# A change to a kernel

A Trainium2 kernel in raw Bass. Each change is traced through the code before it is run; then its result is given, and at the end why.

## The inputs

From the reference program:

~~~python
D_MODEL = 1024
BATCH = 1
SEQ = 256
DEPTH = 2
DEC_BATCH = 8
DEC_SEQ = 1
PAST_LEN = 2048
PAGE_SIZE = 128
D_INNER = D_MODEL
SSM_HEAD_DIM = 64
SSM_HEADS = D_INNER // SSM_HEAD_DIM
SSM_GROUPS = 2
SSM_HPG = SSM_HEADS // SSM_GROUPS
D_STATE = 128
CONV_WIDTH = 4
CONV_DIM = D_INNER + 2 * SSM_GROUPS * D_STATE
SSD_CHUNK = 128
MLA_HEADS = 8
QK_NOPE = 64
QK_ROPE = 32
V_HEAD = 64
Q_LORA = 384
KV_LORA = 256
ROPE_THETA = 10000.0
Q_BLOCK = 128
ATTN_SCALE = (QK_NOPE + QK_ROPE) ** -0.5
PEER_HEADS = 8
N_KEYS = 128
N_EXPERTS = N_KEYS * N_KEYS
PEER_D_KEY = 256
PEER_TOPK = 16
PEER_BLOCK = 128
EPS = 1e-6
_SIZES = (D_MODEL, D_MODEL, D_INNER, CONV_DIM, SSM_HEADS, Q_LORA, KV_LORA, QK_ROPE)
IN_DIM = sum(_SIZES)
SPLIT_POINTS = tuple(int(s) for s in np.cumsum(_SIZES)[:-1])
kernel_name = "hybrid_ssd_mla_peer_step"
~~~

The reference program's inputs, by name, type and shape:

~~~text
x_prompt: float32 [1, 256, 1024]
x_sample: float32 [8, 1, 1024]
cache_latent: float32 [2, 160, 128, 256]
cache_krope: float32 [2, 160, 128, 32]
state_ssm: float32 [2, 8, 2, 8, 64, 128]
state_conv: float32 [2, 8, 3, 1536]
page_table: int32 [8, 16]
norm_mix: float32 [2, 1024]
w_in: float32 [2, 1024, 5296]
b_gate: float32 [2, 2048]
conv_w: float32 [2, 4, 1536]
conv_b: float32 [2, 1536]
dt_bias: float32 [2, 16]
a_log: float32 [2, 16]
d_skip: float32 [2, 16]
ssm_norm: float32 [2, 1024]
w_ssm_proj: float32 [2, 1024, 1024]
q_norm: float32 [2, 384]
w_qb: float32 [2, 384, 768]
kv_norm: float32 [2, 256]
w_kvb: float32 [2, 256, 1024]
w_mla_proj: float32 [2, 512, 1024]
w_out: float32 [2, 1024, 1024]
norm_ffn: float32 [2, 1024]
peer_wq: float32 [2, 1024, 2048]
peer_keys: float32 [2, 8, 2, 128, 128]
peer_u: float32 [2, 16384, 1024]
peer_v: float32 [2, 16384, 1024]
norm_final: float32 [1024]
~~~

## The kernel

This version passes the check below. Parts that the changes do not touch are left out, as marked.

~~~python
from contextlib import ExitStack
import numpy as np
import concourse.bass as bass
from concourse import mybir
ALU = mybir.AluOpType
ACT = mybir.ActivationFunctionType
AX = mybir.AxisListType
F32 = mybir.dt.float32
I32 = mybir.dt.int32
U32 = mybir.dt.uint32
D_MODEL, SEQ, DEPTH, SAMPLES = 1024, 256, 2, 8
TOKENS = SEQ + SAMPLES
HEADS, GROUPS, HEAD_DIM, D_STATE, CONV = 16, 2, 64, 128, 4
CONV_DIM = D_MODEL + 2 * GROUPS * D_STATE
A_HEADS, NOPE, ROPE, V_HEAD, Q_LORA, KV_LORA = 8, 64, 32, 64, 384, 256
# ... lines 16 to 18 left out
P_HEADS, N_KEYS, TOPK = 8, 128, 16
# ... lines 20 to 22 left out
P = 128
TILES = [(0, P), (P, P), (SEQ, SAMPLES)]
DC = D_MODEL // P
C_DT = 3 * D_MODEL + CONV_DIM
IN_DIM = C_DT + HEADS + Q_LORA + KV_LORA + ROPE
BLOCK = 256
GATE_A, GATE_B, Z_COL, XBC = 0, D_MODEL, 2 * D_MODEL, 3 * D_MODEL
TAIL = [(0, 272), (272, 256), (528, 160)]
# ... lines 31 to 34 left out
CONV_OUT = CONV_ROW - PAD
S_COL = PAD + SEQ
CC = CONV_DIM // P
# ... lines 38 to 46 left out
UNITS = [(t, hh) for t in range(2) for hh in range(P_HEADS)] + [(2, 0)]
# ... lines 48 to 55 left out
def projection_steps():
# ... lines 57 to 59 left out
    for hh in range(2, P_HEADS):
        begun = TOPK * (hh - 2) - (2 if hh == P_HEADS - 1 else 0)
        at = (2, 6, 10) if hh > 2 else (11, 12, 14)
# ... lines 63 to 65 left out
    for hh, begun in ((0, LATE_HEADS), (1, LATE_HEADS + 8)):
# ... lines 67 to 69 left out
    for half in range(2):
# ... lines 71 to 73 left out
SCORED = [(0, (0,)), (1, (0,))] + [(hh, (0, 1)) for hh in range(2, P_HEADS)] + [(0, (1,)), (1, (1,))]
SCORES_AT = {(hh, t): n + 1 for n, (hh, tiles) in enumerate(SCORED) for t in tiles}
# ... lines 76 to 97 stand in the diff
PLACES = 3
CONSTS = {}
def constants():
# ... lines 101 to 115 left out
    half = ROPE // 2
# ... lines 117 to 122 left out
    at = 0
# ... lines 124 to 130 left out
        self.eng, self.full, self.free, self.banks = eng, full, free, banks
        self.n, self.base = 0, 0
    def fill(self, ahead=0):
        self.eng.wait_ge(self.free, self.base + self.n + ahead + 1)
        return self.banks[(self.n + ahead) % 4]
    def filled(self, ins):
        ins.then_inc(self.full, 1)
        self.n += 1
    def all_emptied(self):
        self.eng.wait_ge(self.free, self.base + self.n + 4)
    def read(self, ahead=0):
        self.eng.wait_ge(self.full, self.base + self.n + ahead + 1)
        return self.banks[(self.n + ahead) % 4]
    def emptied(self, ins, wait=False, banks=1):
        ins.then_inc(self.free, banks)
        self.n += banks
        if wait:
            self.eng.wait_ge(self.free, self.base + self.n + 4)
# ... lines 149 to 156 left out
        self.eng, self.sem, self.n, self.base = eng, sem, 0, 0
# ... lines 158 to 162 left out
        self.base, self.per, self.at = i * per, per, self.n
# ... lines 164 to 167 left out
def cut(names, offset=0):
    out = {}
    for name, size in names:
        out[name] = (offset, offset + size)
        offset += size
    return out, offset
ARENA_SSD, A1 = cut([
# ... lines 175 to 178 left out
def share(table, name, first, size):
    table[name] = (first, first + size)
    return first + size
share(ARENA_SSD, "el", ARENA_SSD["sig"][0], 2048)
share(ARENA_SSD, "rawt", ARENA_SSD["xdt"][0], CONV_DIM)
share(ARENA_SSD, "hs", 640, 1024)
# ... lines 185 to 191 stand in the diff
E1 = share(ARENA_SSD, "xde", W1, 1024)
# ... lines 193 to 219 stand in the diff
def build(nc, layers, a, out):
    (o_yp, o_ys, o_latp, o_krp, o_ssmp, o_convp, o_lats, o_krs, o_ssms, o_convs) = out
    a = dict(a, next_norm=a["norms"][1:DEPTH + 1, :])
    with ExitStack() as ctx:
        def sb(name, cols, dt=F32):
            return ctx.enter_context(nc.sbuf_tensor(name, [P, cols], dt))
        sems = {}
        def sem(name):
            if name not in sems:
                sems[name] = ctx.enter_context(nc.semaphore(name))
            return sems[name]
# ... lines 231 to 235 left out
        def of_layer(name, l):
            ap = a[name]
            rest = "bcdef"[: len(ap.shape) - 1]
            s = ap[bass.ds(l, 1)] if len(ap.shape) == 1 else ap[(bass.ds(l, 1),) + (slice(None),) * len(rest)]
            return s.rearrange(f"a {' '.join(rest)} -> (a {rest[0]}) {' '.join(rest[1:])}")
        consts = sb("consts", CONST_ARRAY.shape[1])
        cst = lambda name: consts[:, CONSTS[name][0]:CONSTS[name][1]]
        ident, triu, ones = cst("ident"), cst("triu"), cst("ones")
# ... lines 244 to 247 left out
        h = hbuf[:, :].rearrange("p (t d) -> p t d", t=3)
# ... lines 249 to 255 stand in the diff
        latents, lat_cols = cut([("lat", 3 * KV_LORA), ("kpe", 3 * ROPE), ("latt", 2 * TOKENS), ("kpet", TOKENS), ("cqt", 3 * TOKENS)])
        latroom = sb("latents", lat_cols)
        of_latents = lambda name: latroom[:, latents[name][0]:latents[name][1]]
        lat = of_latents("lat").rearrange("p (t r) -> p t r", t=3)
        kpe = of_latents("kpe").rearrange("p (t r) -> p t r", t=3)
        latt = of_latents("latt").rearrange("p (c t) -> p c t", c=2)
        kpet4 = of_latents("kpet")
# ... lines 263 to 279 left out
        arena = sb("arena", max(A1 + 2048, A3))
        ps = ctx.enter_context(nc.psum_tensor("ps", [P, 8, 512], F32))
        def place(table):
            return lambda name: arena[:, table[name][0]:table[name][1]]
        ssd, mla, peer = place(ARENA_SSD), place(ARENA_ATT), place(ARENA_PEER)
        zt = ssd("z").rearrange("p (c t) -> p c t", c=DC)
        yt = zt
        pad = ssd("pad").rearrange("p (c t) -> p c t", c=CC)
# ... lines 288 to 294 left out
        bcs = ssd("bcs")
        xdt = ssd("xdt").rearrange("p (t d) -> p t d", t=2)
        cb = ssd("cb").rearrange("p (k l) -> p k l", k=4)
        hpt = ssd("hpt").rearrange("p (g q) -> p g q", g=2)
# ... lines 299 to 308 left out
        wkb = mla("wkb").rearrange("p (q r) -> p q r", q=4)
        wvb = mla("wvb").rearrange("p (c n) -> p c n", c=2)
        held = mla("held").rearrange("p (k i w) -> p k i w", k=HELD, i=HALF_PAGES)
# ... lines 312 to 325 stand in the diff
        conv_s = conv[:, :, S_COL:S_COL + CONV * SAMPLES].rearrange("p c (b k) -> p c b k", k=CONV)
        pad_s = pad[:, :, S_COL:S_COL + CONV * SAMPLES].rearrange("p c (b k) -> p c b k", k=CONV)
# ... lines 328 to 350 left out
        marks = {}
        ring = peer("ring").rearrange("p (k d) -> p k d", k=RING)
        keyst = peer("keyst").rearrange("p (k d) -> p k d", k=2 * P_HEADS)
        keysc = peer("sc").rearrange("p (h t s n) -> p h t s n", h=P_HEADS, t=2, s=2)
# ... lines 355 to 364 left out
        wq_spare = by_chunk(shared[:, 2 * A_HEADS * TOKENS - DC * BLOCK:])
# ... lines 366 to 393 left out
        with nc.Fori(0, layers) as layer:
            with nc.Block() as block:
                @block.tensor
                def _(pe):
                    wide = Ring(pe, sem("wide_full"), sem("wide_free"), (0, 1, 2, 3))
                    aux = Ring(pe, sem("aux_full"), sem("aux_free"), (4, 5, 6, 7))
# ... lines 400 to 406 left out
                    def product(dst, w, rhs, chunks, start=True, stop=True):
                        for c in range(chunks):
                            last = pe.matmul(dst, w(c), rhs(c), start=start and c == 0, stop=stop and c == chunks - 1)
                            if state["fresh"]:
                                last.then_inc(sem("blocks_begun"), 1)
                                state["fresh"] = False
                        return last
# ... lines 414 to 433 left out
                        pe.wait_ge(sem("wide_free"), 4 + marks["parts"])
# ... lines 435 to 498 left out
                        pe.wait_ge(sem("aux_free"), 4 + marks["ht", t])
# ... lines 500 to 507 left out
                    pe.wait_ge(sem("aux_free"), 4 + marks["ht"])
# ... lines 509 to 597 left out
                    pe.wait_ge(sem("aux_free"), 4 + marks["dtt"])
# ... lines 599 to 644 left out
                    def rotary(m):
# ... lines 646 to 662 left out
                        aux.filled(last)
# ... lines 664 to 682 stand in the diff
                        if m % 2 == 0:
                            state["w"] = next_block(DC, BLOCK)
                        w = state["w"]
# ... lines 686 to 703 stand in the diff
                        b = aux.fill()
# ... lines 705 to 730 stand in the diff
                        if m % 4 == 0:
                            if lo == 0:
                                state["mla", m] = next_block(4, 2 * BLOCK)
                            state["fresh"] = (m == 0) == (lo == 0)
                        w = state["mla", m - m % 4]
                        b = aux.fill()
                        aux.filled(product(ps[:, b, 0:hi - lo], lambda c: w[:, c, (m % 4) * P:(m % 4 + 1) * P], lambda c: ot[:, c, lo:hi], 4))
# ... lines 738 to 755 left out
                        pe.wait_ge(sem("wide_free"), 4 + marks["half", i])
# ... lines 757 to 770 left out
                    def prompt_pieces(pieces):
                        for piece, at in pieces:
                            if piece == "scores":
                                prompt_scores(*at)
                            elif piece == "ssm":
# ... lines 776 to 789 stand in the diff
                    b = aux.fill()
                    for c in range(2):
                        pe.matmul(ps[0:SAMPLES, b, 0:64].rearrange("p (b h) -> p b h", b=SAMPLES), latt[:, c, SEQ:TOKENS], qs[:, :, c, 0:A_HEADS],
# ... lines 793 to 821 left out
                                pe.wait_ge(sem("spare_load"), 16)
# ... lines 823 to 832 left out
                            pe.wait_ge(sem("wide_free"), 4 + marks["turned", 1])
# ... lines 834 to 837 left out
                    def scores(hh, tiles):
                        pe.wait_ge(sem("wide_free"), 4 + marks["q", hh])
# ... lines 840 to 857 left out
                    pe.wait_ge(sem("mixed"), 1)
# ... lines 859 to 874 left out
                    pe.wait_ge(sem("aux_free"), 4 + aux.n)
# ... lines 876 to 881 left out
                    for q in range(2):
                        b = aux.fill()
                        for c in range(4 * q, 4 * q + 4):
# ... lines 885 to 899 stand in the diff
                    queries(1, 1, 0, P)
                    pe.wait_ge(sem("mixed"), 2)
# ... lines 902 to 909 left out
                    pe.wait_ge(sem("aux_free"), 4 + marks["sums"])
# ... lines 911 to 940 left out
                            pe.wait_ge(sem("aux_free"), 4 + marks["x", 1])
# ... lines 942 to 966 left out
                def _(dve):
                    aux = Ring(dve, sem("aux_full"), sem("aux_free"), (4, 5, 6, 7))
                    own = Own(dve, sem("vector_steps"))
                    then = own.then
                    dve.nop().then_inc(sem("aux_free"), 4)
# ... lines 972 to 981 left out
                    heads = lambda ap: ap.rearrange("p (h k) -> p h k", h=HEADS)
                    def conv_taps(i):
                        dve.wait_ge(sem("wide_free"), 4 + marks["tail0"] + 4 * i + 4)
                        for k in range(CONV):
                            for q in range(4):
                                c = i * 4 + q
                                dst = conv[:, c, 0:CONV_OUT]
# ... lines 989 to 1041 left out
                    dve.wait_ge(sem("wide_free"), 4 + marks["tail0"])
# ... lines 1043 to 1059 left out
                    dve.wait_ge(sem("wide_free"), 4 + marks["xbc"])
# ... lines 1061 to 1114 left out
                    dve.wait_ge(sem("aux_free"), 4 + aux.n)
# ... lines 1116 to 1132 left out
                        dve.wait_ge(sem("wide_free"), 4 + marks["rows", s])
# ... lines 1134 to 1167 left out
                    def rotary(c, dst, table):
# ... lines 1169 to 1176 left out
                    rotary(1, rot, "sinf")
                    for g in range(GROUPS):
                        b = aux.read()
# ... lines 1180 to 1200 stand in the diff
                        then(dve.reciprocal(yinv[:, g, :], yroot[:, g, :]))
                    def y_normed(chunks):
# ... lines 1203 to 1213 left out
                    def ssm(m):
                        b = aux.read()
                        aux.emptied(dve.tensor_tensor(gate[:, m, :], gate[:, m, :], ps[:, b, 0:TOKENS], ALU.mult))
                    def prompt_scores(t, q):
                        width = P * (t + 1)
                        b = aux.read()
                        src = ps[:, b, :].rearrange("p (k t) -> p k t", k=2)
                        dst = sc[:, q:q + 5:4, :]
                        if t == 1:
                            dve.tensor_copy(dst[:, :, 0:P], src[:, :, 0:P])
                        aux.emptied(dve.tensor_tensor(dst[:, :, t * P:width], src[:, :, t * P:width], bc(cst("causal"), 1, 2), ALU.add))
                    def prompt_maxima(t):
                        dve.wait_ge(sem("aux_free"), 4 + aux.n)
                        then(dve.tensor_reduce(amax, sc[:, :, 0:P * (t + 1)], AX.X, ALU.max))
                        dve.tensor_scalar(anm, amax, -SCALE, None, ALU.mult).then_inc(sem("scores_max"), 1)
                    def prompt_probs(t):
                        width = P * (t + 1)
                        dve.wait_ge(sem("scores_exp"), t + 1)
                        then(dve.reciprocal(ainv, asum))
                        dve.tensor_tensor(sc[:, :, 0:width], sc[:, :, 0:width], bc(ainv, 2, width), ALU.mult).then_inc(sem("probs_ready"), 1)
                    def prompt_turns(t, k, q):
                        copy4(pt[k][:, 4 * q:4 * q + 4, :].rearrange("p h t -> p (h t)"))
# ... lines 1236 to 1247 stand in the diff
                        if m % 4 == 3:
                            last = dve.tensor_tensor(gate[:, m - 3:m + 1, lo:hi], gate[:, m - 3:m + 1, lo:hi], gate[:, DC + m - 3:DC + m + 1, lo:hi], ALU.add)
                            if m == DC - 1:
                                last.then_inc(sem("mixed"), 1)
                    def half_maxima(i):
                        dve.wait_ge(sem("wide_full"), marks["half", i])
# ... lines 1254 to 1258 left out
                    def half_turns(i):
                        b = aux.read()
                        aux.emptied(dve.tensor_copy(pts[:, i % 2, :, :, 0:A_HEADS], ps[:, b, 0:256].rearrange("p (j g h) -> p j g h", j=2, g=4)[:, :, :, 0:A_HEADS]))
                        dve.wait_ge(sem("aux_free"), 4 + aux.n)
                        dve.nop().then_inc(sem("half_turned"), 1)
# ... lines 1264 to 1271 left out
                                                                 op0=ALU.mult, op1=ALU.add))
# ... lines 1273 to 1294 stand in the diff
                            y_normed(range(4, 6))
# ... lines 1296 to 1304 left out
                    dve.wait_ge(sem("wide_free"), 4 + marks["half", HALVES - 1])
# ... lines 1306 to 1344 left out
                    aux.emptied(dve.tensor_tensor(f_wd[:, :, 0:A_HEADS], bc(ps[:, b, 0:SAMPLES], 2, A_HEADS), bc(cst("sel8"), 1, SAMPLES), ALU.mult), wait=True)
                    dve.nop().then_inc(sem("sample_mix"), 1)
# ... lines 1347 to 1350 left out
                    dve.wait_ge(sem("ffn_row_load"), 16)
# ... lines 1352 to 1370 stand in the diff
                        for k in range(2):
                            at = [slice(TOPK * half + 8 * k, TOPK * half + 8 * k + 8) for half in range(2)]
# ... lines 1373 to 1423 left out
                    def weights(u):
                        at = TOPK * (u % 2)
# ... lines 1426 to 1431 left out
                    def column(n):
                        u, j = SLOT[n]
                        at = TOPK * (u % 2) + j
# ... lines 1435 to 1485 left out
                            dve.wait_ge(sem("wide_free"), 4 + marks["q", 3])
# ... lines 1487 to 1503 left out
                            dve.wait_ge(sem("wide_free"), 4 + marks["q", 1])
# ... lines 1505 to 1516 left out
                def _(act):
                    wide = Ring(act, sem("wide_full"), sem("wide_free"), (0, 1, 2, 3))
                    act.nop().then_inc(sem("wide_free"), 4)
# ... lines 1520 to 1564 left out
                        act.wait_ge(sem("wide_free"), wide.base + wide.n + 4)
# ... lines 1566 to 1583 left out
                    act.wait_ge(sem("wide_free"), 4 + marks["tail"])
# ... lines 1585 to 1599 left out
                    act.wait_ge(sem("wide_free"), 4 + marks["tail"] + DC)
# ... lines 1601 to 1620 left out
                    act.wait_ge(sem("aux_full"), marks["y_diag", 0, 0])
# ... lines 1622 to 1625 left out
                    act.wait_ge(sem("aux_full"), marks["y_diag", 0, 1])
                    exponents(1, 2)
                    exponents(1, 3)
                    act.wait_ge(sem("wide_free"), 4 + wide.n)
# ... lines 1630 to 1642 left out
                    for c in range(DC):
                        act.wait_ge(sem("aux_free"), 4 + marks["y_turned"] + c + 1)
                        last = act.activation(ysq[:, c, :], zt[:, c, :], ACT.Square)
                        if c % 4 == 3:
# ... lines 1647 to 1656 stand in the diff
                        if i >= 2:
                            act.wait_ge(sem("aux_full"), marks["values", i - 2])
# ... lines 1659 to 1678 left out
                    act.wait_ge(sem("aux_free"), 4 + marks["x", 0])
# ... lines 1680 to 1685 left out
                    def scored_bank(ins):
                        ins.then_inc(sem("scores_out"), 1)
                        scored[0] += 1
                        act.wait_ge(sem("scores_out"), scored[0])
                        wide.emptied(act.nop())
# ... lines 1691 to 1697 stand in the diff
                    def sample_scores_out():
                        b = wide.read()
                        scored_bank(act.copy(keysamp.rearrange("p s n -> p (s n)"), ps[:, b, 0:256]))
# ... lines 1701 to 1704 left out
                    def gelu(n):
                        u, j = SLOT[n]
                        at = TOPK * (u % 2) + j
# ... lines 1708 to 1718 left out
                            act.wait_ge(sem("aux_free"), 4 + marks["x", 1])
# ... lines 1720 to 1745 left out
                def _(sp):
# ... lines 1747 to 1757 left out
                    def tail_block(n):
                        first, cols = TAIL[n]
# ... lines 1760 to 1781 left out
                    sp.dma_start(kvn[:, :], of_layer("kv_norm", layer).partition_broadcast(P)).then_inc(sem("head_loads"), 16)
                    sp.dma_start(qn[:, :], of_layer("q_norm", layer).rearrange("(p c) -> p c", c=3)).then_inc(sem("head_loads"), 16)
# ... lines 1784 to 1790 left out
                        block_of(w_in, GATE_A, k)
# ... lines 1792 to 1797 stand in the diff
                    block_of(w_in, GATE_B, 2)
                    half_pages(0, numbers, range(4, 6))
                    block_of(w_in, GATE_B, 3)
# ... lines 1801 to 1807 stand in the diff
                            block_of(w_ssm, 0, SSM_LOADS[i])
                        numbers = half_numbers(i)
                        sp.wait_ge(sem("aux_full"), marks["values", i - HELD])
                        half_pages(i, numbers)
                    mla_block(0)
                    sp.wait_ge(sem("aux_full"), marks["ssm"])
                    sp.dma_start(wblock(count[0] % 2, 4, 2 * BLOCK), w_mla[:, :, 2 * BLOCK:4 * BLOCK]).then_inc(sem(f"block{count[0] % 2}_loads"), 16)
                    count[0] += 1
                    for k in range(4):
                        if k % 2 == 0:
                            sp.wait_ge(sem("aux_full"), marks["values", 13 + k // 2])
                        sp.dma_start(wout[k], w_out[:, :, k * BLOCK:(k + 1) * BLOCK]).then_inc(sem(f"wout{k}_load"), 16)
                    w_q = of_layer("peer_wq", layer).rearrange("k p (c n) -> k p c n", c=DC)
                    sp.dma_start(wq_home, w_q[0]).then_inc(sem("home_loads"), 16)
                    sp.wait_ge(sem("lat_stores"), 64)
                    sp.wait_ge(sem("aux_full"), marks["samples_mixed"])
# ... lines 1824 to 1835 stand in the diff
                        sp.dma_start(wblock(count[0] % 2, DC, BLOCK), w_q[head]).then_inc(sem(f"block{count[0] % 2}_loads"), 16)
                        count[0] += 1
                @block.gpsimd
                def _(pool):
                    pool.dma_start(ssd("cstate")[0:PAD * SAMPLES, :], of_layer("state_conv", layer).rearrange("b k c -> (b k) c")).then_inc(sem("cstate_load"), 16)
                    pool.dma_start(of_layer_out(o_convs, layer)[:, 0:PAD - 1, :], of_layer("state_conv", layer)[:, 1:PAD, :]).then_inc(sem("conv_stores"), 16)
                    h0 = of_layer("state_ssm", layer).rearrange("b g e p n -> b (g e p) n").rearrange("b (q c) n -> b q c n", q=P)
                    h1 = of_layer_out(o_ssms, layer).rearrange("b g e p n -> b (g e p) n").rearrange("b (q c) n -> b q c n", q=P)
                    pool.wait_ge(sem("aux_free"), 4 + marks["ht"])
# ... lines 1845 to 1851 left out
                    pool.wait_ge(sem("aux_free"), 4 + marks["conv_turned"])
# ... lines 1853 to 1870 left out
                    pool.memset(mla("pts"), 0.0).then_inc(sem("pts_zeroed"), 1)
                    pool.wait_ge(sem("qpe_ready"), 1)
                    pool.memset(mla("qs"), 0.0).then_inc(sem("qs_zeroed"), 1)
                    pool.wait_ge(sem("aux_full"), marks["prompt_mixed"])
                    pool.dma_start(nrow[:, :], of_layer("norm_ffn", layer).partition_broadcast(P)).then_inc(sem("ffn_row_load"), 16)
                    pool.wait_ge(sem("aux_full"), marks["newest_scored"])
# ... lines 1877 to 1883 left out
                            pool.wait_ge(sem("aux_full"), marks["heads", 1])
                        elif n in (3, 5, 6):
                            pool.wait_ge(sem("aux_full"), marks["out", n // 2, 1])
# ... lines 1887 to 1930 left out
_INPUTS = ["x_prompt", "x_sample", "state_ssm", "state_conv", "page_table",
# ... lines 1932 to 1937 left out
def kernel(**inputs):
# ... lines 1939 to 1942 left out
    laid = {name: np.asarray(inputs[name]) for name in _INPUTS}
# ... lines 1944 to 1948 left out
    lat, kr = np.asarray(inputs["cache_latent"]), np.asarray(inputs["cache_krope"])
    n_pool = lat.shape[1]
    laid["pages"] = np.concatenate([
        lat.reshape(DEPTH, n_pool, PAGE, 2, P).transpose(0, 1, 4, 3, 2).reshape(DEPTH, n_pool, P, 2 * PAGE),
# ... lines 1953 to 1963 stand in the diff
        arrays["in_" + name] = arr
# ... lines 1965 to 1969 left out
~~~

## The check

Each version is built for the chip and then run in the instruction-level simulator with its race detector on. The run must end, and the outputs must be finite and agree with the reference within bounds. A version can fail by a data race, a semaphore race, a deadlock, NaN or inf, wrong values, a read of memory that it has not written, or a refusal by the build. The simulator fills memory that was never written with NaN and refuses most reads of bytes that still belong to an earlier tile.

## Change 1, to the kernel above

~~~diff
--- before.py
+++ after.py
@@ -76,22 +76,20 @@
 STEPS = projection_steps()
 SAMPLE_QUERIES = LATE_HEADS + 15
 PROMPT_PIECES = {
-    0: [("scores", (0, 0))], 1: [("scores", (0, 1))], 2: [("scores", (0, 2))], 3: [("scores", (0, 3))], 4: [("ssm", (2,))], 5: [("ssm", (3,))],
-    6: [("turns", (0, 0, 0)), ("turns", (0, 0, 1))], 7: [("scores", (1, 1))], 8: [("scores", (1, 2))], 9: [("scores", (1, 3))],
-    10: [("ssm", (4,))], 11: [("ssm", (5,))], 12: [("turns", (1, 0, 0)), ("turns", (1, 0, 1))], 13: [("ssm", (6,))], 14: [("ssm", (7,))],
-    15: [("heads", (0,)), ("heads", (1,)), ("heads", (2,)), ("heads", (3,))],
+    0: [("scores", (0, 0))], 1: [("scores", (0, 1))], 4: [("ssm", (2,))], 5: [("turns", (0, 0, 0)), ("turns", (0, 0, 1))],
+    6: [("values", (0,))], 7: [("scores", (1, 1))], 8: [("ssm", (4,))], 9: [("ssm", (5,))],
+    11: [("turns", (1, 0, 0)), ("turns", (1, 0, 1))], 12: [("ssm", (6,))], 13: [("values", (1,))], 14: [("ssm", (7,))],
 }
 PROMPT_LATER = {
-    1: [("ssm", (0,))], 2: [("ssm", (1,))], 6: [("scores", (1, 0))], 7: [("values", (0, 0, 0))], 8: [("values", (0, 0, 1))], 9: [("values", (0, 1, 0))],
-    10: [("values", (0, 1, 1))], 12: [("turns", (1, 1, 0)), ("turns", (1, 1, 1))], 13: [("values", (1, 0, 0))], 14: [("values", (1, 0, 1))],
-    15: [("values", (1, 1, 0)), ("values", (1, 1, 1))],
+    1: [("ssm", (0,))], 2: [("ssm", (1,))], 5: [("ssm", (3,))], 6: [("scores", (1, 0))], 11: [("turns", (1, 1, 0)), ("turns", (1, 1, 1))],
 }
-PROMPT_PROBS = {5: 0, 11: 1}
-SSM_LOADS = {5: 1, 8: 2, 14: 3}
+PROMPT_PROBS = {3: 0, 9: 1}
+SSM_LOADS = {4: 1, 7: 2, 11: 3}
 PROMPT_EXPS = {
-    3: [("exp", 0, range(0, 4))], 4: [("exp", 0, range(4, 8))],
-    9: [("exp", 1, range(0, 4))], 10: [("exp", 1, range(4, 8))],
+    2: [("exp", 0, range(0, 4))], 3: [("exp", 0, range(4, 8))],
+    8: [("exp", 1, range(0, 4))], 9: [("exp", 1, range(4, 8))],
 }
+ROPE_GROUP = (0, 2, 1, 3)
 V_BIAS = CONV * CC + CC
 V_NORM = V_BIAS + 2 * DC
 VEC_ROWS = V_NORM + DC
@@ -185,7 +183,7 @@
 X1 = share(ARENA_SSD, "xdf", ARENA_SSD["pad"][0], 2048)
 ARENA_SSD["stx"] = ARENA_SSD["xdf"]
 Y1 = share(ARENA_SSD, "ysq", ARENA_SSD["pad"][0], DC * TOKENS)
-ARENA_ATT, A2 = cut([("qpt", 2 * TOKENS), ("pts", 2 * 256)])
+ARENA_ATT, A2 = cut([("qpt", 2 * TOKENS), ("pts", 2 * 256), ("ols", 2 * A_HEADS * SAMPLES)])
 assert A2 <= ARENA_SSD["z"][0]
 W1 = share(ARENA_ATT, "wqb", Y1, 3 * 1024)
 assert W1 <= ARENA_SSD["conv"][0] + 6 * CONV_ROW
@@ -193,27 +191,30 @@
 assert E1 <= ARENA_SSD["conv"][0] + (DC + GROUPS) * CONV_ROW
 ARENA_SSD["stc"] = ARENA_SSD["xde"]
 share(ARENA_ATT, "rot", W1, 2 * TOKENS)
-Q1 = share(ARENA_ATT, "ql", ARENA_SSD["pad"][0], 2 * A_HEADS * TOKENS)
-Q2 = share(ARENA_ATT, "qs", Q1, SAMPLES * 6 * 32)
-S1 = share(ARENA_ATT, "s", Q2, 2048)
+Q2 = share(ARENA_ATT, "qs", ARENA_SSD["pad"][0], SAMPLES * 6 * 32)
+assert Q2 <= ARENA_ATT["wqb"][0]
+K1 = share(ARENA_ATT, "knt", ARENA_ATT["wqb"][0], 4 * SEQ)
+K2 = share(ARENA_ATT, "s", K1, 2048)
+V1 = share(ARENA_ATT, "vv", K2, 2 * A_HEADS * V_HEAD)
+S0 = share(ARENA_ATT, "qnt", V1, 4 * TOKENS)
+S1 = 11584
+assert S0 <= S1 and ARENA_ATT["qnt"][0] >= E1
 H1 = share(ARENA_ATT, "held", S1, HELD * HALF_PAGES * KV_ROW)
 SLOT_COLS = HALF_PAGES * KV_ROW
-Q3 = share(ARENA_ATT, "qnt", S1 + 2 * SLOT_COLS, 4 * TOKENS)
-assert S1 + 2 * SLOT_COLS <= ARENA_SSD["hpt"][0] and Q3 <= ARENA_SSD["bcs"][0] and H1 <= A1
+W2 = share(ARENA_ATT, "wkn", S1 + 2 * SLOT_COLS, 2 * A_HEADS * NOPE)
+assert W2 <= ARENA_SSD["bcs"][0] and ARENA_ATT["wkn"][0] >= ARENA_SSD["cb"][0] and H1 <= A1
 ARENA_ATT["wkb"] = (A1, A1 + 1024)
 ARENA_ATT["wvb"] = (A1 + 1024, A1 + 2048)
-share(ARENA_ATT, "ot", A2, 4 * TOKENS)
 ARENA_PEER, A3 = cut([
     ("scs", 256), ("qz", 2 * 576), ("hr", D_MODEL),
     ("diag", DIAGS * P), ("cand", 256), ("hot", 256), ("top", 32), ("topi", 32), ("topf", 32), ("ctop", 16),
     ("ctopi", 16), ("iw", 16), ("sel1", 16), ("sel2", 16), ("neg", 2), ("wsum", 2), ("winv", 2),
     ("wexp", 32), ("dots", 32), ("gel", 32), ("idx", TOPK * len(UNITS)), ("sc", 4096), ("keyst", 2048), ("ring", RING * ROW),
 ])
-share(ARENA_PEER, "wq0", ARENA_PEER["sc"][0] + 1024, DC * BLOCK)
-assert ARENA_PEER["wq0"][0] >= ARENA_ATT["ql"][0] and ARENA_PEER["wq0"][1] <= ARENA_ATT["ql"][1]
+share(ARENA_PEER, "wq0", ARENA_PEER["sc"][0] + 2048, DC * BLOCK)
+assert ARENA_PEER["wq0"][0] >= ARENA_ATT["knt"][0] and ARENA_PEER["wq0"][1] <= ARENA_ATT["s"][1]
 share(ARENA_PEER, "wq_early", ARENA_PEER["qz"][0], DC * BLOCK)
 assert ARENA_PEER["wq_early"][1] <= ARENA_PEER["hr"][1]
-SCORE_ROOM = (0, 1, 6, 7, 2, 3, 4, 5)
 share(ARENA_ATT, "wout01", S1 + SLOT_COLS, 2 * DC * BLOCK)
 share(ARENA_ATT, "wout23", S1 + 2 * SLOT_COLS, 2 * DC * BLOCK)
 assert ARENA_PEER["sc"][0] > ARENA_SSD["z"][1] and ARENA_PEER["ring"][0] <= S1
@@ -249,7 +250,7 @@
         shared = sb("ht_tok", 2 * A_HEADS * TOKENS)
         ht = shared[:, 0:DC * TOKENS].rearrange("p (c t) -> p c t", c=DC)
         tok = shared[:, DC * TOKENS + 24:DC * TOKENS + 24 + 3 * TAIL_W].rearrange("p (t n) -> p t n", t=3)
-        ol = shared[:, :].rearrange("p (r h t) -> p r h t", r=2, h=A_HEADS)
+        ot = shared[:, DC * TOKENS + 24:DC * TOKENS + 24 + 4 * TOKENS].rearrange("p (c t) -> p c t", c=4)
         wring = sb("wring", 2 * DC * 272)
         gates = sb("gate", 2 * DC * TOKENS)
         gate = gates[:, :].rearrange("p (c t) -> p c t", c=2 * DC)
@@ -312,14 +313,16 @@
         qpt = mla("qpt").rearrange("p (c t) -> p c t", c=2)
         rot = mla("rot").rearrange("p (c t) -> p c t", c=2)
         pts = mla("pts").rearrange("p (k j g h) -> p k j g h", k=2, j=2, g=4)
-        ql = mla("ql").rearrange("p (c h t) -> p c h t", c=2, h=A_HEADS)
+        ols = mla("ols").rearrange("p (c h b) -> p c h b", c=2, h=A_HEADS)
+        knt = mla("knt").rearrange("p (q t) -> p q t", q=4)
+        vv = mla("vv").rearrange("p (t n) -> p t n", t=2)
+        wkn = mla("wkn").rearrange("p (c n) -> p c n", c=2)
         qs = mla("qs").rearrange("p (b k h) -> p b k h", b=SAMPLES, k=6)
         qnt = mla("qnt").rearrange("p (q t) -> p q t", q=4)
         wqb = mla("wqb").rearrange("p (c n) -> p c n", c=3)
         sc = mla("s").rearrange("p (h t) -> p h t", h=A_HEADS)
         pt = [ap.rearrange("p (h t) -> p h t", h=A_HEADS) for ap in (mla("wkb"), nrow[:, :])]
         wout = [mla(name)[:, k * DC * BLOCK:(k + 1) * DC * BLOCK].rearrange("p (c n) -> p c n", c=DC) for name in ("wout01", "wout23") for k in range(2)]
-        ot = mla("ot").rearrange("p (c t) -> p c t", c=4)
         obs = hbuf[:, 0:2048].rearrange("p (b r) -> p b r", b=SAMPLES)
         probs = hbuf[:, 2048:2560].rearrange("p (k t) -> p k t", k=2)
         fin = hbuf[:, 2560:3072]
@@ -664,19 +667,30 @@
                     marks["y_sums"] = aux.n
                     pe.wait_ge(sem("wkv_load"), 32)
                     pe.wait_ge(sem("wide_free"), 4 + marks["qn"])
+                    latent = (wide.fill(), aux.fill())
                     for q in range(4):
                         for c in range(2):
-                            for e, ring_ in enumerate((wide, aux)):
-                                b = ring_.fill()
-                                ring_.filled(pe.matmul(ps[:, b, 0:TOKENS], wkb[64 * e:64 * e + 64, q, c * P:(c + 1) * P], qnt[64 * e:64 * e + 64, q, :],
-                                                       start=True, stop=True))
+                            last = [pe.matmul(ps[:, latent[e], (2 * q + c) * SAMPLES:(2 * q + c + 1) * SAMPLES], wkb[64 * e:64 * e + 64, q, c * P:(c + 1) * P],
+                                              qnt[64 * e:64 * e + 64, q, SEQ:TOKENS], start=True, stop=True) for e in range(2)]
+                    wide.filled(last[0])
+                    aux.filled(last[1])
                     marks["ql"] = wide.n
+                    pe.wait_ge(sem("qpe_ready"), 1)
                     b = aux.fill()
                     for hh in range(A_HEADS):
-                        pick = ident[:, 32 * (hh % 4):32 * (hh % 4) + 32]
+                        pick = ident[:, 32 * ROPE_GROUP[hh % 4]:32 * ROPE_GROUP[hh % 4] + 32]
                         for g in range(4):
                             last = pe.matmul(ps[32 * g:32 * g + 32, b, hh * SAMPLES:(hh + 1) * SAMPLES], pick, qpt[:, hh // 4, SEQ:TOKENS], start=True, stop=True)
                     aux.filled(last)
+                    pe.wait_ge(sem("wkn_load"), 16)
+                    for q in range(4):
+                        b = wide.fill()
+                        wide.filled(product(ps[:, b, 0:SEQ], lambda c: wkn[:, c, q * P:(q + 1) * P], lambda c: latt[:, c, 0:SEQ], 2))
+                    marks["keys"] = wide.n
+                    for t in range(2):
+                        b = wide.fill()
+                        wide.filled(product(ps[:, b, :], lambda c: latt[:, c, t * P:(t + 1) * P], lambda c: wvb[:, c, :], 2))
+                    marks["vv"] = wide.n
                     def ssm(m):
                         if m == 0:
                             pe.wait_ge(sem("yt_ready"), 1)
@@ -686,18 +700,24 @@
                         b = aux.fill()
                         aux.filled(product(ps[:, b, 0:TOKENS], lambda c: w[:, c, (m % 2) * P:(m % 2 + 1) * P], lambda c: yt[:, c, :], DC))
                         marks["ssm"] = aux.n
-                    def prompt_scores(t, q):
+                    def prompt_scores(t, j):
                         width = P * (t + 1)
-                        b = aux.fill()
-                        dst = [ps[:, b, k * 256:k * 256 + width] for k in range(2)]
+                        if (t, j) == (0, 0):
+                            pe.wait_ge(sem("wide_free"), 4 + marks["keys"])
+                        banks = (aux.fill(), aux.fill(ahead=1))
+                        dst = [[ps[:, banks[e], k * 256:k * 256 + width] for k in range(2)] for e in range(2)]
                         for k in range(2):
-                            for c in range(2):
-                                pe.matmul(dst[k], ql[:, c, q + 4 * k, t * P:(t + 1) * P], latt[:, c, 0:width], start=k == 0 and c == 0, stop=False,
-                                          skip_group_check=True)
+                            for e in range(2):
+                                pe.matmul(dst[e][k], qnt[64 * e:64 * e + 64, j + 2 * k, t * P:(t + 1) * P], knt[64 * e:64 * e + 64, j + 2 * k, 0:width],
+                                          start=k == 0, stop=False, skip_group_check=True)
                         for k in range(2):
-                            last = pe.matmul(dst[k], qpt[32 * q:32 * q + ROPE, k, t * P:(t + 1) * P], kpet4[32 * q:32 * q + ROPE, 0:width],
-                                             start=False, stop=True, skip_group_check=True)
-                        aux.filled(last)
+                            last = []
+                            for e in range(2):
+                                r = 32 * ROPE_GROUP[2 * j + e]
+                                last.append(pe.matmul(dst[e][k], qpt[r:r + ROPE, k, t * P:(t + 1) * P], kpet4[r:r + ROPE, 0:width],
+                                                      start=False, stop=True, skip_group_check=True))
+                        for e in range(2):
+                            aux.filled(last[e])
                     def prompt_turns(t, k, q):
                         if (k, q) == (0, 0):
                             pe.wait_ge(sem("probs_ready"), t + 1)
@@ -705,26 +725,28 @@
                         for hh in range(4 * q, 4 * q + 4):
                             last = turn(ps[:, b, (hh % 4) * P:(hh % 4 + 1) * P], sc[:, hh, k * P:(k + 1) * P], P)
                         aux.filled(last)
-                    def prompt_values(t, c, q):
-                        if (c, q) == (0, 0):
-                            pe.wait_ge(sem("prompt_turned"), t + 1)
-                        b = aux.fill()
-                        if (t, c, q) == (1, 0, 0):
-                            marks["mixed", 0] = aux.n
-                        for k in range(t + 1):
-                            last = pe.matmul(ps[:, b, :], lat[:, k, c * P:(c + 1) * P], pt[k][:, 4 * q:4 * q + 4, :], start=k == 0, stop=k == t)
+                    def prompt_values(t):
+                        if t == 0:
+                            pe.wait_ge(sem("wide_free"), 4 + marks["vv"])
+                        pe.wait_ge(sem("prompt_turned"), t + 1)
+                        b = aux.fill()
+                        for q in range(4):
+                            for k in range(t + 1):
+                                for e in range(2):
+                                    last = pe.matmul(ps[64 * e:64 * e + 64, b, q * P:(q + 1) * P], vv[:, k, (2 * q + e) * 64:(2 * q + e + 1) * 64],
+                                                     pt[k][:, 2 * q + e, :], start=q == 0 and k == 0, stop=k == t, skip_group_check=True)
                         aux.filled(last)
-                    def heads_out(q, lo, hi):
-                        if q == 0:
-                            pe.wait_ge(sem("aux_free"), 4 + marks["mixed", min(lo, 1)])
-                        b = aux.fill()
-                        for k in range(2):
-                            hh = 2 * q + k
+                        marks["heads", t] = aux.n
+                    def sample_heads():
+                        pe.wait_ge(sem("aux_free"), 4 + marks["mixed", 1])
+                        b = aux.fill()
+                        for q in range(4):
                             for c in range(2):
-                                last = pe.matmul(ps[k * 64:k * 64 + 64, b, 0:hi - lo], wvb[:, c, hh * 64:(hh + 1) * 64], ol[:, c, hh, lo:hi],
-                                                 start=c == 0, stop=c == 1)
+                                for e in range(2):
+                                    last = pe.matmul(ps[64 * e:64 * e + 64, b, q * SAMPLES:(q + 1) * SAMPLES], wvb[:, c, (2 * q + e) * 64:(2 * q + e + 1) * 64],
+                                                     ols[:, c, 2 * q + e, :], start=q == 0 and c == 0, stop=c == 1, skip_group_check=True)
                         aux.filled(last)
-                        marks["heads", min(lo, 1)] = aux.n
+                        marks["heads", 1] = aux.n
                     def mla(m, lo, hi):
                         if m == 0:
                             pe.wait_ge(sem("aux_free"), 4 + marks["heads", min(lo, 1)])
@@ -776,14 +798,12 @@
                                 ssm(*at)
                             elif piece == "turns":
                                 prompt_turns(*at)
-                            elif piece == "heads":
-                                heads_out(*at, 0, P)
                             else:
                                 prompt_values(*at)
                                 marks["prompt_mixed"] = aux.n
                     for i in range(HALVES):
                         half_scores(i)
-                        prompt_pieces(PROMPT_PIECES[i])
+                        prompt_pieces(PROMPT_PIECES.get(i, ()))
                         half_turns(i)
                         prompt_pieces(PROMPT_LATER.get(i, ()))
                         half_values(i)
@@ -885,15 +905,13 @@
                             last = turn(ps[:, b, (c % 4) * P:(c % 4 + 1) * P], rows_of(0, c), P)
                         aux.filled(last)
                     marks["turned", 0] = aux.n
-                    heads_out(0, P, TOKENS)
-                    heads_out(1, P, TOKENS)
+                    sample_heads()
                     pe.wait_ge(sem("aux_free"), 4 + marks["turned", 0])
                     queries(0, 0, 0, P)
                     queries(0, 1, 0, P)
-                    heads_out(2, P, TOKENS)
+                    mla(0, P, TOKENS)
                     scores(0, (0,))
-                    heads_out(3, P, TOKENS)
-                    for m in range(DC):
+                    for m in range(1, DC):
                         mla(m, P, TOKENS)
                     marks["late_mla"] = aux.n
                     queries(1, 0, 0, P)
@@ -1180,21 +1198,16 @@
                         aux.emptied(dve.tensor_scalar(ymean[:, g, :], ps[:, b, 0:TOKENS], float(GROUPS) / D_MODEL, EPS, ALU.mult, ALU.add))
                     dve.wait_ge(sem("aux_free"), 4 + aux.n)
                     dve.tensor_tensor(qpt, qpt, rot, ALU.add).then_inc(sem("qpe_ready"), 1)
-                    for q in range(4):
-                        for c in range(2):
-                            b = aux.read()
-                            aux.emptied(dve.tensor_copy(ql[:, c, 2 * q + 1, :], ps[:, b, 0:TOKENS]))
-                    dve.wait_ge(sem("wide_free"), 4 + marks["ql"])
-                    dve.wait_ge(sem("aux_free"), 4 + aux.n)
-                    dve.nop().then_inc(sem("ring_free"), 1)
                     dve.wait_ge(sem("qs_zeroed"), 1)
-                    for c in range(2):
-                        dve.tensor_copy(qs[:, :, c, 0:A_HEADS], ql[:, c, :, SEQ:].rearrange("p h b -> p b h"))
+                    b = aux.read()
+                    aux.emptied(dve.tensor_copy(qs[:, :, 0:2, 1:A_HEADS:2].rearrange("p b c q -> p q c b"),
+                                                ps[:, b, 0:64].rearrange("p (q c b) -> p q c b", q=4, c=2)))
                     b = aux.read()
                     for k in range(4):
                         last = dve.tensor_scalar(qs[:, :, 2 + k, 0:A_HEADS], ps[:, b, 0:64].rearrange("p (h b) -> p b h", b=SAMPLES),
                                                  cst("quarter")[:, k:k + 1], None, ALU.mult)
                     aux.emptied(last, wait=True)
+                    dve.wait_ge(sem("wide_free"), 4 + marks["ql"])
                     dve.nop().then_inc(sem("qs_ready"), 1)
                     dve.wait_ge(sem("y_root"), 1)
                     for g in range(GROUPS):
@@ -1236,12 +1249,9 @@
                         if (k, q) == (t, 1):
                             dve.wait_ge(sem("aux_free"), 4 + aux.n)
                             dve.nop().then_inc(sem("prompt_turned"), 1)
-                    def prompt_values(t, c, q):
+                    def prompt_values(t):
                         b = aux.read()
-                        aux.emptied(dve.tensor_copy(ol[:, c, 4 * q:4 * q + 4, t * P:(t + 1) * P], ps[:, b, :].rearrange("p (h t) -> p h t", h=4)))
-                    def heads_out(q, lo, hi):
-                        b = aux.read()
-                        aux.emptied(dve.tensor_copy(ot[:, q, lo:hi], ps[:, b, 0:hi - lo]))
+                        aux.emptied(dve.tensor_copy(ot[:, :, t * P:(t + 1) * P], ps[:, b, :].rearrange("p (q t) -> p q t", q=4)))
                     def mla_gated(m, lo, hi):
                         b = aux.read()
                         aux.emptied(dve.tensor_tensor(gate[:, DC + m, lo:hi], gate[:, DC + m, lo:hi], ps[:, b, 0:hi - lo], ALU.mult), wait=m % 4 == 3)
@@ -1273,22 +1283,21 @@
                     def prompt_pieces(pieces):
                         for piece, at in pieces:
                             if piece == "scores":
-                                prompt_scores(*at)
-                                if at[1] == 3:
+                                for e in range(2):
+                                    prompt_scores(at[0], 2 * at[1] + e)
+                                if at[1] == 1:
                                     prompt_maxima(at[0])
                             elif piece == "ssm":
                                 ssm(*at)
                             elif piece == "turns":
                                 prompt_turns(*at)
-                            elif piece == "heads":
-                                heads_out(*at, 0, P)
                             else:
                                 prompt_values(*at)
                     for i in range(HALVES):
                         half_maxima(i)
                         if i == 0:
                             y_normed(range(0, 4))
-                        prompt_pieces(PROMPT_PIECES[i])
+                        prompt_pieces(PROMPT_PIECES.get(i, ()))
                         half_turns(i)
                         prompt_pieces(PROMPT_LATER.get(i, ()))
                         if i == 0:
@@ -1352,19 +1361,19 @@
                     px_rows((0,))
                     b = aux.read()
                     turned = ps[:, b, :].rearrange("p (j c g k) -> p j c g k", j=2, c=2, g=4)
-                    dve.tensor_copy(ol[:, 0, :, SEQ:].rearrange("p h (j g) -> p j g h", j=2), turned[:, :, 0, :, 0:A_HEADS])
-                    aux.emptied(dve.tensor_copy(ol[:, 1, :, SEQ:].rearrange("p h (j g) -> p j g h", j=2), turned[:, :, 1, :, 0:A_HEADS]))
+                    dve.tensor_copy(ols[:, 0, :, :].rearrange("p h (j g) -> p j g h", j=2), turned[:, :, 0, :, 0:A_HEADS])
+                    aux.emptied(dve.tensor_copy(ols[:, 1, :, :].rearrange("p h (j g) -> p j g h", j=2), turned[:, :, 1, :, 0:A_HEADS]))
                     for q in range(2):
                         b = aux.read()
                         aux.emptied(dve.tensor_copy(ht[:, 4 * q:4 * q + 4, 0:P], ps[:, b, :].rearrange("p (c t) -> p c t", c=4)))
-                    for q in range(4):
-                        heads_out(q, P, TOKENS)
+                    b = aux.read()
+                    aux.emptied(dve.tensor_copy(ot[:, :, SEQ:TOKENS], ps[:, b, 0:4 * SAMPLES].rearrange("p (q b) -> p q b", q=4)))
                     def best_experts(u):
                         t, hh = UNITS[u]
                         r = P
                         if t < 2:
                             dve.wait_ge(sem("scores_out"), SCORES_AT[hh, t])
-                            halves = [keysc[:, SCORE_ROOM[hh], t, half, :] for half in range(2)]
+                            halves = [keysc[:, hh, t, half, :] for half in range(2)]
                         else:
                             dve.wait_ge(sem("scores_out"), len(SCORED) + 1)
                             halves = [keysamp[:, half, :] for half in range(2)]
@@ -1647,10 +1656,16 @@
                             last.then_inc(sem("y_squares"), 1)
                     act.wait_ge(sem("aux_free"), 4 + marks["y_sums"])
                     act.activation(yroot, ymean, ACT.Sqrt).then_inc(sem("y_root"), 1)
+                    act.wait_ge(sem("qs_zeroed"), 1)
+                    b = wide.read()
+                    wide.emptied(act.copy(qs[:, :, 0:2, 0:A_HEADS:2].rearrange("p b c q -> p q c b"),
+                                          ps[:, b, 0:64].rearrange("p (q c b) -> p q c b", q=4, c=2)))
                     for q in range(4):
-                        for c in range(2):
-                            b = wide.read()
-                            wide.emptied(act.copy(ql[:, c, 2 * q, :], ps[:, b, 0:TOKENS]))
+                        b = wide.read()
+                        wide.emptied(act.copy(knt[:, q, :], ps[:, b, 0:SEQ]))
+                    for t in range(2):
+                        b = wide.read()
+                        wide.emptied(act.copy(vv[:, t, :], ps[:, b, :]))
                     def half_exp(i):
                         s = i // 2
                         act.wait_ge(sem("half_max"), i + 1)
@@ -1691,7 +1706,7 @@
                     def scores_out(hh, tiles):
                         b = wide.read()
                         cols = slice(2 * P * tiles[0], 2 * P * (tiles[-1] + 1))
-                        scored_bank(act.copy(keysc[:, SCORE_ROOM[hh], tiles[0]:tiles[-1] + 1, :, :].rearrange("p t s n -> p (t s n)"), ps[:, b, cols]))
+                        scored_bank(act.copy(keysc[:, hh, tiles[0]:tiles[-1] + 1, :, :].rearrange("p t s n -> p (t s n)"), ps[:, b, cols]))
                     def sample_copies_out(half):
                         b = wide.read()
                         wide.emptied(act.copy(hr[:, half * 512:(half + 1) * 512], ps[:, b, :]))
@@ -1792,6 +1807,7 @@
                     block_of(w_in, GATE_B, 0)
                     block_of(w_in, GATE_B, 1)
                     sp.wait_ge(sem("el_used"), 1)
+                    sp.dma_start(wkn, of_layer("w_kn", layer)).then_inc(sem("wkn_load"), 16)
                     numbers = half_numbers(0)
                     half_pages(0, numbers, range(0, 2))
                     half_pages(0, numbers, range(2, 4))
@@ -1801,7 +1817,7 @@
                     half_pages(0, numbers, range(6, 8))
                     half_pages(1, half_numbers(1))
                     block_of(w_ssm, 0, 0)
-                    sp.wait_ge(sem("ring_free"), 1)
+                    sp.wait_ge(sem("wide_full"), marks["keys"])
                     half_pages(2, half_numbers(2))
                     for i in range(HELD, HALVES):
                         if i in SSM_LOADS:
@@ -1824,12 +1840,11 @@
                     sp.dma_start(wq_latents, w_q[1]).then_inc(sem("latents_load"), 16)
                     sp.wait_ge(sem("wide_full"), marks["q", 0, 0])
                     sp.dma_start(wq_home, w_q[4]).then_inc(sem("home_loads"), 16)
-                    sp.wait_ge(sem("aux_full"), marks["heads", 1])
-                    sp.dma_start(wq_spare, w_q[0]).then_inc(sem("spare_load"), 16)
                     assert count[0] == marks["wq_block"]
                     load_block(w_q[2], DC, BLOCK)
                     sp.wait_ge(sem("aux_full"), marks["late_mla"])
                     sp.dma_start(wq_early, w_q[3]).then_inc(sem("early_load"), 16)
+                    sp.dma_start(wq_spare, w_q[0]).then_inc(sem("spare_load"), 16)
                     for head, used in ((5, None), (6, 2), (7, 5)):
                         if used is not None:
                             sp.wait_ge(sem("wide_full"), marks["q", used])
@@ -1953,11 +1968,12 @@
         kr.reshape(DEPTH, n_pool, 4, PAGE // 4, ROPE).transpose(0, 1, 2, 4, 3).reshape(DEPTH, n_pool, P, PAGE // 4),
         lat], axis=3)
     wq = np.asarray(inputs["w_qb"]).reshape(DEPTH, Q_LORA, A_HEADS, NOPE + ROPE)
-    rotary = wq[..., NOPE:]
+    rotary = wq[..., [4 * c + ROPE_GROUP[g] for c in range(2) for g in range(4)], NOPE:]
     laid["w_qb"] = np.concatenate([w.reshape(DEPTH, Q_LORA, -1) for w in (
         wq[..., :NOPE], rotary, np.concatenate([rotary[..., ROPE // 2:], rotary[..., :ROPE // 2]], axis=3))], axis=2)
     wkv = np.asarray(inputs["w_kvb"]).reshape(DEPTH, KV_LORA, A_HEADS, NOPE + V_HEAD)
     laid["w_kb"] = wkv[..., :NOPE].transpose(0, 2, 3, 1).reshape(DEPTH, 4, P, KV_LORA).transpose(0, 2, 1, 3)
+    laid["w_kn"] = wkv[..., :NOPE].reshape(DEPTH, 2, P, A_HEADS * NOPE).transpose(0, 2, 1, 3)
     laid["w_vb"] = wkv[..., NOPE:].reshape(DEPTH, 2, P, A_HEADS * V_HEAD).transpose(0, 2, 1, 3)
     for name in laid:
         arr = np.ascontiguousarray(laid[name])
~~~

### Trace

1. Hunks in order:
- Schedule tables are rewritten and `ROPE_GROUP` is added.
- Arena: `ols`, `knt`, `vv` and `wkn` are new; `qs`, `s`, `qnt` and `wq0` move; `ql` and the arena `ot` go; `S1 = 11584`.
- `ot` moves into `shared`.
- PE: sample-only `ql`, then keys, `vv`, scores in 64-row pairs, values straight to heads, and `sample_heads`.
- DVE: the matching copies; `ring_free` goes.
- ACT: `qs`, `knt` and `vv` copies.
- SP: a `wkn` load, a new wait before `half_pages(2)`, and the `wq_spare` load later.
- Host: the rotary permutation and `w_kn`.

2. Arena numbers. The old chain gave S1 = pad + 4224 + 1536 + 2048 = pad + 7808. With 11584 this puts pad at 3776, which fits `hs` ending at 1664 plus 2112 columns of `z`. On that base `qs` is 3776–5312, `knt` 5888–6912, `s` 6912–8960, `vv` 8960–9984 and `qnt` 9984–11040, below S1. `A2` is 528+512+128 = 1168, below 1664. The new buffers do not overlap each other.

3. Is `qs` zeroed over live `ysq` (same start)? Pool waits `qpe_ready`. DVE raises that after `aux.read()` of the y sums, so the PE reads of `ysq` have ended. Both writers, ACT (`0:A_HEADS:2`) and DVE (`1:A_HEADS:2`), wait `qs_zeroed`. Their elements are disjoint. DVE raises `qs_ready` only after `wide_free` reaches 4 + `marks["ql"]` and its own copies are out. Closed.

4. `vv` shares its start with `rot`, and `knt` with `wqb`. PE waits `qpe_ready`, which follows the last `rot` read, before the key matmuls. ACT writes only after those banks are full, and PE matmuls complete in order, so the `wqb` products are finished. Closed for these two buffers. The `stc` traffic lies in left-out lines.

5. Latent banks: `latent = (wide.fill(), aux.fill())`. Row tile 0–63 writes only the wide bank and 64–127 only the aux bank. The Trainium skill's PSUM page warns that different row tiles must not share a bank at once, and here they do not. Columns run (2q+c)*8, 0 to 56, all single-matmul groups. The reading order `(q c b)` matches, and head 2q+e goes to stride-2 columns from e.

6. Does the handshake hang? PE fills one aux bank, then waits `qpe_ready`; DVE raises that before reading the bank. Wide use is 1 + 4 + 2 = 7 banks over four slots, and ACT drains in the same order. ACT's `qs_zeroed` depends on Pool and `qpe_ready` only. No cycle.

7. Prompt scores, t=1, j=1: `fill()` and `fill(ahead=1)` take two banks. For k=1, e=1 the pair is 3, head 4+2+1 = 7. The rope row is 32*`ROPE_GROUP[3]` = 96 in chunk 1. For j=1, e=0, `ROPE_GROUP[2]` = 1 gives row 32; the host puts head 4c+`ROPE_GROUP[g]` at place g, and (0,2,1,3) is its own inverse, so row 32 holds head 2. DVE reads q = 2j+e into `sc[:, q:q+5:4]`, heads 2j+e and 4+2j+e. `start=k == 0` clears each bank once; k=1 finds clear bits and overwrites; rope accumulates. Each bank's row tiles (0–63 with 32–63, for example) overlap in rows, unlike the two disjoint halves. Correct.

8. Values: for q=0, k=0, e=0 clears quadrants 0–1 and e=1 clears 2–3. Later q finds clear bits and k=1 adds. Output partition 64e, columns q*128, fits `ot[:, q, ...]`. `sample_heads` follows the same form over c. The PSUM page's per-quadrant rule supports both.

9. Schedule. Scores t=0 fall in halves 0 and 1, maxima in 1, exps in 2 and 3, probs in 3, turns in 5, values in 6. Scores t=1 fall in 6 and 7, maxima in 7, exps in 8 and 9, probs in 9, turns in 11, values in 13. Can t=1 scores overwrite t=0 probabilities? They come after the half-5 turns on PE, and DVE writes only on their full banks. Could DVE's probs in the same half as the exps hang? `half_maxima(i)` opens DVE's iteration, so ACT already has its input. Missing keys use `.get`.

10. SSM blocks: loads at SP halves 4, 7 and 11 serve uses at 4, 8 and 12. The load at 7 needs at most block 1 begun in half 4, and that half's pages were loaded earlier by SP. At 11, block 2 has begun in 8. No cycle.

11. `half_pages(2)` now waits `wide_full` at `marks["keys"]`. `wkn` sits at the start of slot 2 and is fully read then. Did `ring_free` also cover earlier readers? The fourth key fill needs the `ql` bank emptied by ACT, and the keys follow `qpe_ready` from DVE. Both earlier dependencies remain.

12. `ot` spans 2136–3192 of `shared`; `wq_spare` starts at 4224 − 2048 = 2176. They overlap, but the spare load now follows `late_mla`, the last `ot` read. Printed PE order issues `mla(7)` before `queries(1, 0, 0, P)`; the spare wait is in a left-out place. `ht` ends at 2112 and stays clear.

13. `wq0` at sc+2048 covers rooms 4–7, heads 4–7, as the old `SCORE_ROOM` did for rooms 2–5. Its first load follows `marks["values", 14]`, after the last `sc` and `knt` reads in halves 11 and 7. `wq_early` over `ols` waits `late_mla`.

14. `wkn` loads over the `cb`/`hpt` span after `el_used`. PE waits `wkn_load` ≥ 16, so the read is ordered. Which reads `el_used` covers is left out. `qnt` likewise now lands on late `conv` columns; old `qnt` overlaid `hpt`, so the state product was finished by then, though the full list of readers is not printed. `w_kn` is [P, 2, 512] with head-major columns, matching rows 64e of `knt`.

15. No printed line yields a fault. The riskiest access is the `wkn` DMA over `cb`/`hpt`, closed by `sp.wait_ge(sem("el_used"), 1)` as far as the print shows; a race there, or at `qnt`, is the remaining risk. The forecast is a pass.

Verdict before the run: it passes the check (chance of passing: 73 in 100).

### Result

The version passed the check. It also gave the right result on a Trainium2 chip.

## Why change 1 passed

A near version failed with a data race:

~~~text
RaceCondition: Single-core race (core 0)
READ(arena) without proper synchronization with prior op WRITE(arena) which is DVE instruction #190, but this READ is only synchronized with DVE instructions through #187.
Prior Instruction I-3621 : DVE TensorTensor wait:S[aux_free]>=66 out=[dt.float32@arena_set:[[27052, 128], [1, 528]]] in=[dt.float32@arena_set:[[27052, 128], [1, 528]], dt.float32@arena_set+8960:[[27052, 128], [1, 528]]] op=AluOpType.add  update:S[qpe_ready]++1
[cut]
~~~

From that version to this one:

~~~diff
--- before.py
+++ after.py
@@ -676,4 +676,5 @@
                     aux.filled(last[1])
                     marks["ql"] = wide.n
+                    pe.wait_ge(sem("qpe_ready"), 1)
                     b = aux.fill()
                     for hh in range(A_HEADS):
~~~

The fragile place is the rope matmuls that read `qpt[:, hh // 4, SEQ:TOKENS]`. DVE finishes that buffer in `dve.tensor_tensor(qpt, qpt, rot, ALU.add).then_inc(sem("qpe_ready"), 1)`.

Before the change, eight aux fills came first. The bank ring then made the rope fill wait for `ql` copies that DVE issued after the add, so the order came by accident. Now a single aux bank precedes the rope bank, and `aux.fill()` can succeed before the add is done. `pe.wait_ge(sem("qpe_ready"), 1)` restores the order; it is the one line by which the near version differs.

That version's message names the prior write: I-3621, DVE #190, a 528-column output at arena offset 0, which is `qpt`, with an input at 8960, which is `rot`. The read was synchronized only through #187. The message as printed does not name the reader; it is likely the first `pick` matmul.

The rule comes from the code and the message: a read on another engine must be ordered behind the write, here by a wait that the write's own increment, or one on a later DVE compute instruction, satisfies. The Trainium skill's overview page agrees that engines are ordered only through semaphores.

The trace in hindsight. The pass was reached without closing the decisive pair. Step 4 quotes the `qpe_ready` wait only for "before the key matmuls" and `rot`, and step 6 only for a hang; no step asks what orders the `pick` reads of `qpt` after the add.

The base 3776 in step 2 is confirmed: 3776 + 2112 + 3072 = 8960, the offset that the message prints. Recounts of 1168, 11040, 2136–3192 and 2176 agree.

Steps 9, 10, 12 and 14 leaned on left-out lines for the half loop, block ring, `spare_load` place, and the readers behind `el_used` and `qnt`. For the simulator the pass settles step 15's doubts about `wkn` and `qnt`. The chip run gave the right result, which does not by itself exclude a race.

To carry over. When a change cuts the number of bank-ring fills ahead of a matmul, check whether the ring's back-pressure was what ordered its other operands after their writer, and find the explicit semaphore wait that now does so.
